# Sync-engine tail of the expert loop: the waits and loads that bring the result planes back

A Trainium2 kernel in raw Bass, reviewed for correctness before it was run.

## The reference

~~~python
import jax, jax.numpy as jnp
from jax import lax
import numpy as np
D_MODEL = 1024
BATCH = 1
SEQ = 512
DEPTH = 1
D_MIX = D_MODEL
GDN_HEADS = 4
GDN_DK = 128
GDN_DV = 128
GDN_QK = GDN_HEADS * GDN_DK
GDN_V = GDN_HEADS * GDN_DV
GDN_CONV = 4
GDN_CHUNK = 64
CF_CH = D_MIX - GDN_V
CF_KERNEL = 31
N_EXPERTS = 32
TOP_K = 4
D_FF = D_MODEL
SWIGLU_LIMIT = 7.0
SWIGLU_ALPHA = 1.702
MOE_BLOCK = 128
NORM_EPS = 1e-6
OFF_Q = 0
OFF_K = OFF_Q + GDN_QK
OFF_V = OFF_K + GDN_QK
OFF_Z = OFF_V + GDN_V
OFF_B = OFF_Z + GDN_V
OFF_A = OFF_B + GDN_HEADS
OFF_CF = OFF_A + GDN_HEADS
IN_COLS = OFF_CF + 2 * CF_CH
kernel_name = "hybrid_gdn_conformer_moe_block"
def _rmsnorm(x, w):
    xf = x.astype(jnp.float32)
    y = xf * lax.rsqrt(jnp.mean(xf * xf, axis=-1, keepdims=True) + NORM_EPS)
    return (y * w.astype(jnp.float32)).astype(x.dtype)
def _layernorm(x, w, b):
    xf = x.astype(jnp.float32)
    mu = jnp.mean(xf, axis=-1, keepdims=True)
    xc = xf - mu
    y = xc * lax.rsqrt(jnp.mean(xc * xc, axis=-1, keepdims=True) + NORM_EPS)
    return (y * w.astype(jnp.float32) + b.astype(jnp.float32)).astype(x.dtype)
def _gated_rmsnorm(o, w, z):
    of = o.astype(jnp.float32)
    y = of * lax.rsqrt(jnp.mean(of * of, axis=-1, keepdims=True) + NORM_EPS) * w.astype(jnp.float32)
    return (y * jax.nn.silu(z.astype(jnp.float32))).astype(z.dtype)
def _l2norm(t):
    return t * lax.rsqrt(jnp.sum(t * t, axis=-1, keepdims=True) + NORM_EPS)
def _causal_dwconv(x, w):
    width, ch = w.shape
    return lax.conv_general_dilated(
        x, w[:, None, :].astype(x.dtype), window_strides=(1,), padding=[(width - 1, 0)],
        dimension_numbers=("NWC", "WIO", "NWC"), feature_group_count=ch)
def _chunked_gated_delta_rule(q, k, v, g, beta):
    f32 = jnp.float32
    b, s, h, dk = q.shape
    dv = v.shape[-1]
    c = GDN_CHUNK
    n = s // c
    q = q.astype(f32) * (dk ** -0.5)
    k, v, g, beta = k.astype(f32), v.astype(f32), g.astype(f32), beta.astype(f32)
    def chunks(t):
        return t.reshape(b, n, c, h, -1).transpose(0, 3, 1, 2, 4)
    q, k, v = chunks(q), chunks(k), chunks(v)
    g = g.reshape(b, n, c, h).transpose(0, 3, 1, 2)
    beta = beta.reshape(b, n, c, h).transpose(0, 3, 1, 2)
    g = jnp.cumsum(g, axis=-1)
    causal = jnp.tril(jnp.ones((c, c), dtype=bool))
    strict = jnp.tril(jnp.ones((c, c), dtype=bool), k=-1)
    diff = g[..., :, None] - g[..., None, :]
    decay = jnp.exp(jnp.where(causal, diff, -jnp.inf))
    kb = k * beta[..., None]
    vb = v * beta[..., None]
    a_strict = jnp.where(strict, jnp.einsum("bhncd,bhnmd->bhncm", kb, k) * decay, 0.0)
    lower = jnp.eye(c, dtype=f32) + a_strict
    rhs = jnp.concatenate([vb, kb * jnp.exp(g)[..., None]], axis=-1)
    sol = lax.linalg.triangular_solve(lower, rhs, left_side=True, lower=True, unit_diagonal=True)
    u_val = sol[..., :dv]
    w_key = sol[..., dv:]
    intra = jnp.einsum("bhncd,bhnmd->bhncm", q, k) * decay
    q_dec = q * jnp.exp(g)[..., None]
    k_tail = k * jnp.exp(g[..., -1:] - g)[..., None]
    g_tot = jnp.exp(g[..., -1])
    xs = tuple(jnp.moveaxis(t, 2, 0) for t in (u_val, w_key, q_dec, k_tail, intra, g_tot))
    def step(state, inp):
        u_c, w_c, qd_c, kt_c, in_c, gt_c = inp
        v_new = u_c - jnp.einsum("bhcd,bhde->bhce", w_c, state)
        o_c = jnp.einsum("bhcd,bhde->bhce", qd_c, state) + jnp.einsum("bhcm,bhme->bhce", in_c, v_new)
        state = state * gt_c[..., None, None] + jnp.einsum("bhcd,bhce->bhde", kt_c, v_new)
        return state, o_c
    state0 = jnp.zeros((b, h, dk, dv), f32)
    _, o = lax.scan(step, state0, xs)
    return o.transpose(1, 0, 3, 2, 4).reshape(b, s, h, dv)
def _moe(xn, w_router, b_router, w_gate_up, b_gate_up, w_down, b_down):
    b, s, d = xn.shape
    t = b * s
    xt = xn.reshape(t, d)
    logits = (xt @ w_router + b_router).astype(jnp.float32)
    top_val, top_idx = lax.top_k(logits, TOP_K)
    gates = jax.nn.softmax(top_val, axis=-1)
    p = t * TOP_K
    e_flat = top_idx.reshape(p).astype(jnp.int32)
    tok_flat = jnp.arange(p, dtype=jnp.int32) // TOP_K
    g_flat = gates.reshape(p)
    order = jnp.argsort(e_flat)
    e_s, tok_s, g_s = e_flat[order], tok_flat[order], g_flat[order]
    counts = jnp.bincount(e_s, length=N_EXPERTS).astype(jnp.int32)
    padded = ((counts + MOE_BLOCK - 1) // MOE_BLOCK) * MOE_BLOCK
    start = jnp.cumsum(counts) - counts
    pend = jnp.cumsum(padded)
    pstart = pend - padded
    dest = pstart[e_s] + (jnp.arange(p, dtype=jnp.int32) - start[e_s])
    n_blocks = -(-p // MOE_BLOCK) + N_EXPERTS
    rows = n_blocks * MOE_BLOCK
    row_tok = jnp.full((rows,), t, jnp.int32).at[dest].set(tok_s)
    row_gate = jnp.zeros((rows,), jnp.float32).at[dest].set(g_s)
    blk_start = jnp.arange(n_blocks, dtype=jnp.int32) * MOE_BLOCK
    blk_exp = jnp.minimum(jnp.searchsorted(pend, blk_start, side="right"), N_EXPERTS - 1)
    x_pad = jnp.concatenate([xt, jnp.zeros((1, d), xt.dtype)], axis=0)
    xb = x_pad[row_tok].reshape(n_blocks, MOE_BLOCK, d)
    def expert_block(args):
        x_blk, e = args
        hid = x_blk @ w_gate_up[e] + b_gate_up[e]
        gate, up = hid[:, :D_FF], hid[:, D_FF:]
        gate = jnp.minimum(gate, SWIGLU_LIMIT)
        up = jnp.clip(up, -SWIGLU_LIMIT, SWIGLU_LIMIT)
        glu = gate * jax.nn.sigmoid(SWIGLU_ALPHA * gate)
        return ((up + 1.0) * glu) @ w_down[e] + b_down[e]
    yb = lax.map(expert_block, (xb, blk_exp))
    weighted = yb.reshape(rows, d).astype(jnp.float32) * row_gate[:, None]
    y = jax.ops.segment_sum(weighted, row_tok, num_segments=t + 1)[:t]
    return y.astype(xn.dtype).reshape(b, s, d)
def setup_inputs(seed: int = 0) -> dict:
    key = jax.random.key(seed)
    ks = jax.random.split(key, 20)
    f32 = jnp.float32
    nrm = lambda k, shape, sc: jax.random.normal(k, shape, f32) * sc
    return {
        "x": jax.random.normal(ks[0], (BATCH, SEQ, D_MODEL), f32),
        "attn_norm_w": 1.0 + nrm(ks[1], (DEPTH, D_MODEL), 0.02),
        "w_in": nrm(ks[2], (DEPTH, D_MODEL, IN_COLS), D_MODEL ** -0.5),
        "gdn_conv_w": nrm(ks[3], (DEPTH, GDN_CONV, 2 * GDN_QK + GDN_V), GDN_CONV ** -0.5),
        "gdn_a_log": jnp.log(jax.random.uniform(ks[4], (DEPTH, GDN_HEADS), f32, 1.0, 16.0)),
        "gdn_dt_bias": nrm(ks[5], (DEPTH, GDN_HEADS), 0.1),
        "gdn_norm_w": 1.0 + nrm(ks[6], (DEPTH, GDN_DV), 0.02),
        "cf_dw_w": nrm(ks[7], (DEPTH, CF_KERNEL, CF_CH), CF_KERNEL ** -0.5),
        "cf_dw_b": nrm(ks[8], (DEPTH, CF_CH), 0.02),
        "cf_ln_w": 1.0 + nrm(ks[9], (DEPTH, CF_CH), 0.02),
        "cf_ln_b": nrm(ks[10], (DEPTH, CF_CH), 0.02),
        "w_out": nrm(ks[11], (DEPTH, D_MIX, D_MODEL), D_MIX ** -0.5),
        "ffn_norm_w": 1.0 + nrm(ks[12], (DEPTH, D_MODEL), 0.02),
        "w_router": nrm(ks[13], (DEPTH, D_MODEL, N_EXPERTS), D_MODEL ** -0.5),
        "b_router": nrm(ks[14], (DEPTH, N_EXPERTS), 0.01),
        "w_gate_up": nrm(ks[15], (DEPTH, N_EXPERTS, D_MODEL, 2 * D_FF), D_MODEL ** -0.5),
        "b_gate_up": nrm(ks[16], (DEPTH, N_EXPERTS, 2 * D_FF), 0.02),
        "w_down": nrm(ks[17], (DEPTH, N_EXPERTS, D_FF, D_MODEL), D_FF ** -0.5),
        "b_down": nrm(ks[18], (DEPTH, N_EXPERTS, D_MODEL), 0.02),
        "final_norm_w": 1.0 + nrm(ks[19], (D_MODEL,), 0.02),
    }
def reference(x, attn_norm_w, w_in, gdn_conv_w, gdn_a_log, gdn_dt_bias, gdn_norm_w,
              cf_dw_w, cf_dw_b, cf_ln_w, cf_ln_b, w_out, ffn_norm_w, w_router, b_router,
              w_gate_up, b_gate_up, w_down, b_down, final_norm_w):
    b, s, _ = x.shape
    for l in range(DEPTH):
        h = _rmsnorm(x, attn_norm_w[l])
        proj = h @ w_in[l]
        qkv = jax.nn.silu(_causal_dwconv(proj[..., OFF_Q:OFF_Z], gdn_conv_w[l]))
        q = _l2norm(qkv[..., :GDN_QK].astype(jnp.float32).reshape(b, s, GDN_HEADS, GDN_DK))
        k = _l2norm(qkv[..., GDN_QK:2 * GDN_QK].astype(jnp.float32).reshape(b, s, GDN_HEADS, GDN_DK))
        v = qkv[..., 2 * GDN_QK:].reshape(b, s, GDN_HEADS, GDN_DV)
        z = proj[..., OFF_Z:OFF_B].reshape(b, s, GDN_HEADS, GDN_DV)
        beta = jax.nn.sigmoid(proj[..., OFF_B:OFF_A].astype(jnp.float32))
        g = -jnp.exp(gdn_a_log[l].astype(jnp.float32)) * jax.nn.softplus(
            proj[..., OFF_A:OFF_CF].astype(jnp.float32) + gdn_dt_bias[l].astype(jnp.float32))
        o = _chunked_gated_delta_rule(q, k, v, g, beta)
        out_a = _gated_rmsnorm(o, gdn_norm_w[l], z).reshape(b, s, GDN_V)
        cf = proj[..., OFF_CF:]
        u = cf[..., :CF_CH] * jax.nn.sigmoid(cf[..., CF_CH:])
        u = _causal_dwconv(u, cf_dw_w[l]) + cf_dw_b[l]
        u = jax.nn.silu(_layernorm(u, cf_ln_w[l], cf_ln_b[l]))
        mix = jnp.concatenate([out_a.astype(x.dtype), u.astype(x.dtype)], axis=-1)
        x = x + mix @ w_out[l]
        x = x + _moe(_rmsnorm(x, ffn_norm_w[l]), w_router[l], b_router[l],
                     w_gate_up[l], b_gate_up[l], w_down[l], b_down[l])
    return _rmsnorm(x, final_norm_w)
_drawn_inputs = setup_inputs
def setup_inputs(seed=0):
    import zlib
    import numpy as np
    out = dict(_drawn_inputs(seed))
    spreads = {}
    factors = {'gdn_dt_bias': 4.383, 'b_gate_up': 5.714, 'b_down': 6.606, 'final_norm_w': 2.831}
    for name, (base, spread) in spreads.items():
        noise = np.random.default_rng([zlib.crc32(name.encode()), seed]).standard_normal(out[name].shape)
        drawn = base * np.exp(spread * noise) if base else spread * noise
        out[name] = __import__('jax').numpy.asarray(drawn.astype(out[name].dtype))
    for name, factor in factors.items():
        out[name] = (out[name] * factor).astype(out[name].dtype)
    return out
~~~

## The kernel before

This version passed the check below.

Parts that the change does not touch are left out, as marked.

~~~python
from contextlib import ExitStack
import concourse.bass as bass
from concourse import mybir
F32 = mybir.dt.float32
I32 = mybir.dt.int32
BF16 = mybir.dt.bfloat16
ALU = mybir.AluOpType
ACT = mybir.ActivationFunctionType
AX_X = mybir.AxisListType.X
P = 128
CHUNK = 64
TOP_K = 4
EPS = 1e-6
LIMIT = 7.0
ALPHA = 1.702
GROUP = 32
GROUPS = 4
CAP = GROUP * GROUPS
STAGES = 4
MID = 16
def block_kernel(nc, x, attn_norm_w, w_in, gdn_conv_w, gdn_a_log, gdn_dt_bias, gdn_norm_w, cf_dw_w, cf_dw_b,
                 cf_ln_w, cf_ln_b, w_out, ffn_norm_w, w_router, b_router, w_gate_up, b_gate_up, w_down,
                 b_down, final_norm_w, out):
    _, SEQ, D = x.shape
    H = gdn_a_log.shape[1]
    DK = gdn_norm_w.shape[1]
    QK = H * DK
    CF = cf_dw_w.shape[2]
    TAPS = cf_dw_w.shape[1]
    CONV = gdn_conv_w.shape[1]
    E = w_router.shape[2]
    T = SEQ // P
    KC = D // P
    CT = CF // P
    TH = T * H
    HALF = D // 2
    QD = D // 4
    PAD = TAPS - 1
    OFF_Z = 3 * QK
    OFF_BA = OFF_Z + QK
    OFF_CF = OFF_BA + 2 * H
    SLOT = 2 * D
    NR_ROWS = SEQ
    PAST = 4 * SEQ
    PADS = TOP_K * PAST
    ROUNDS_MAX = -(-SEQ // CAP)
# ... lines 47 to 51 left out
    with ExitStack() as ctx:
        def sb(name, cols, dt=F32):
            return ctx.enter_context(nc.sbuf_tensor(name, [P, cols], dt))
        def sem(name):
            return ctx.enter_context(nc.semaphore(name))
# ... lines 57 to 101 left out
        HS = T * CHUNK
# ... lines 103 to 127 left out
        LEVELS = [1, 2, 4, 8, 16, 32]
# ... lines 129 to 148 left out
        PT = take(CT, 52)
# ... lines 150 to 173 left out
        S = view(sqbuf, 0, H, P)
# ... lines 175 to 182 left out
        GT = vbuf[0:E, :]
# ... lines 184 to 189 left out
        sg = view(zrows, 0, GROUPS, KC * GROUP)
        u2 = view(zrows, CAP * 8, GROUPS, KC * GROUP)
        g2 = view(intra, 0, GROUPS, KC * GROUP)
        actT = view(intra, CAP * 8, GROUPS, KC * GROUP)
        yb = view(rows, 0, GROUPS, QD)
        y_end = view(wq, CAP * 16, GROUPS, QD)
        finw = rows[:, D:2 * D]
        fin = view(hbuf, 0, T, D)
        PLANES = [None, view(dslots, 0, T, D), view(ring, 4 * SLOT, T, D), view(ring, 6 * SLOT, T, D)]
        FIRST_PLANE = [view(convbuf, 0, 2, D), view(qkbuf, 0, 2, D)]
        xT_first = view(sqbuf, 0, GROUPS, KC * GROUP)
        EARLY = {4: rows[:, 0:SLOT], 5: wq[:, SLOT:2 * SLOT]}
        bank = [ctx.enter_context(nc.psum_tensor(f"bank{i}", [P, 512], F32)) for i in range(8)]
        xn_dram = nc.dram_tensor("xn_rows", [NR_ROWS, D], F32, kind="Internal").ap()
        y_dram = nc.dram_tensor("y_rows", [TOP_K * NR_ROWS, D], F32, kind="Internal").ap()
        xn_q = xn_dram.rearrange("r (j n) -> (r j) n", j=4)
        y_q = y_dram.rearrange("r (j n) -> (r j) n", j=4)
        x_in = [sem(f"x_in{t}") for t in range(T)]
        tile_in = [sem(f"tile_in{t}") for t in range(T)]
        slot_in = [sem(f"slot_in{i}") for i in range(12)]
        param_in, gate_in, bias_in, late_in, wr_in = (sem(n) for n in
                                                      ("param_in", "gate_in", "bias_in", "late_in", "wr_in"))
        early_in, first_in = sem("early_in"), sem("first_in")
        plane_in = [sem(f"plane_in{k}") for k in range(TOP_K - 1)]
        last_out, scattered_last = sem("last_out"), sem("scattered_last")
        added = sem("added")
        xn_out = [sem(f"xn_out{i}") for i in range(2)]
        act_self, dve_self, pool_self = sem("act_self"), sem("dve_self"), sem("pool_self")
        consts_ready, masks_ready = sem("consts_ready"), sem("masks_ready")
        params_turned, params_ready, bias_turned, bias_ready = (sem(n) for n in (
            "params_turned", "params_ready", "bias_turned", "bias_ready"))
        rstdx_ready, xs_ready, x_turned, h_act, h_dve = (sem(n) for n in (
            "rstdx_ready", "xs_ready", "x_turned", "h_act", "h_dve"))
        ab_done, ab_copied, ab_turned, g_ready, gsum_done, gc_ready = (sem(n) for n in (
            "ab_done", "ab_copied", "ab_turned", "g_ready", "gsum_done", "gc_ready"))
        cnt_read = sem("cnt_read")
        ab_dve, ab_act, ga_ready, fold_ready = sem("ab_dve"), sem("ab_act"), sem("ga_ready"), sem("fold_ready")
        proj_done, proj_act, proj_dve = (sem(n) for n in ("proj_done", "proj_act", "proj_dve"))
        conv_ready, tanh_ready, silu_ready, sq_ready = (sem(n) for n in (
            "conv_ready", "tanh_ready", "silu_ready", "sq_ready"))
        ssum_done, rs_ready, norm_ready = sem("ssum_done"), sem("rs_ready"), sem("norm_ready")
        gcb_done, kk_done, qk_done, kv_turned = (sem(n) for n in ("gcb_done", "kk_done", "qk_done", "kv_turned"))
        diff_ready, dec_ready, dmask_ready, egb_ready = (sem(n) for n in (
            "diff_ready", "dec_ready", "dmask_ready", "egb_ready"))
        a_ready, in_ready, kv_ready, qd_ready = (sem(n) for n in ("a_ready", "in_ready", "kv_ready", "qd_ready"))
        p_done, p_ready, xx_done, xx_ready = (sem(n) for n in ("p_done", "p_ready", "xx_done", "xx_ready"))
        uw_done, uw_ready = sem("uw_done"), sem("uw_ready")
        cacc_ready, mean_done, xc_ready, csq_ready, var_done, crs_ready, cy_ready, cth_ready, cmix_ready = (
            sem(n) for n in ("cacc_ready", "mean_done", "xc_ready", "csq_ready", "var_done", "crs_ready",
                             "cy_ready", "cth_ready", "cmix_ready"))
        ws_done, vn_ready, su_done, s_ready, o_done, o_copied = (sem(n) for n in (
            "ws_done", "vn_ready", "su_done", "s_ready", "o_done", "o_copied"))
        osq_ready, oss_ready, ors_ready, mix_ready, mix_turned, mixT_ready = (sem(n) for n in (
            "osq_ready", "oss_ready", "ors_ready", "mix_ready", "mix_turned", "mixT_ready"))
        op_done, x2_ready, rstd2_ready, xn_ready, xn_turned, xnT_ready = (sem(n) for n in (
            "op_done", "x2_ready", "rstd2_ready", "xn_ready", "xn_turned", "xnT_ready"))
        lgT_done, lgT_copied, lg_done, mx_ready, ex_ready, gate_ready = (sem(n) for n in (
            "lgT_done", "lgT_copied", "lg_done", "mx_ready", "ex_ready", "gate_ready"))
        pos_done, route_ready = sem("pos_done"), sem("route_ready")
        gm_ready, tg_ready, xnT_half = sem("gm_ready"), sem("tg_ready"), sem("xnT_half")
        gt_done, gt_copied, bd_done, acc_ready = (sem(n) for n in ("gt_done", "gt_copied", "bd_done", "acc_ready"))
        hot_ready, idx_done, idx_ready, gathered, xt_ready = (sem(n) for n in (
            "hot_ready", "idx_done", "idx_ready", "gathered", "xt_ready"))
        gu_used, hid_ready, g2_ready, sg_ready, act_ready = (sem(n) for n in (
            "gu_used", "hid_ready", "g2_ready", "sg_ready", "act_ready"))
        d_used, y_ready, scattered, y_last = sem("d_used"), sem("y_ready"), sem("scattered"), sem("y_last")
        d_last = sem("d_last")
        g2_last, sg_last, act_last = sem("g2_last"), sem("sg_last"), sem("act_last")
        fss_ready, fin_ready, pool_step, landed = (sem(n) for n in ("fss_ready", "fin_ready", "pool_step",
                                                                    "landed"))
        router_ready, rows_known = sem("router_ready"), sem("rows_known")
        norm_halved, csum_ready = sem("norm_halved"), sem("csum_ready")
        class Own:
            def __init__(self, eng, s):
                self.eng, self.s, self.n = eng, s, 0
            def mark(self, ins):
                ins.then_inc(self.s, 1)
                self.n += 1
            def settle(self):
                self.eng.wait_ge(self.s, self.n)
        TILES = [("cf", i // 2, i % 2) for i in range(2 * CT)]
        TILES += [("qkv", i // 3, i % 3) for i in range(3 * H)]
        TILES += [("z", t, 0) for t in range(T)]
        NT = len(TILES)
        Q0 = 2 * CT
        Z0 = Q0 + 3 * H
        CF_A, CF_B = OFF_CF, OFF_CF + CF
        UNITS = [CF_A, CF_B, CF_A + 256, CF_B + 256, 0, QK, 2 * QK, 256, QK + 256, 2 * QK + 256]
        UNIT_OF = {}
        for i in range(2 * CT):
            UNIT_OF[i] = (2 * (i // 4) + i % 2, (i // 2) % 2)
        for i in range(3 * H):
            UNIT_OF[Q0 + i] = (4 + 3 * (i // 6) + i % 3, (i // 3) % 2)
        NU = len(UNITS) + 2
        LAST_TILE = {}
        for i, (u, _) in UNIT_OF.items():
            LAST_TILE[u] = max(LAST_TILE.get(u, 0), i)
        LAST_TILE[NU - 2] = LAST_TILE[NU - 1] = NT - 1
        GDN_STEPS = 16
        XX_STEPS = 2 * len(LEVELS) - 1
        PER_SLOT = [5, 5, 6]
        def gdn_of(s):
            if s < Q0 + 4 or s >= Q0 + 4 + 3 * H:
                return None, []
            h, k = divmod(s - Q0 - 4, 3)
            a = sum(PER_SLOT[:k])
            return h, list(range(a, a + PER_SLOT[k]))
        def unit_ap(u):
            return view(ring, (u % 8) * SLOT, KC, 256) if u < NU - 2 else view(ring, (u % 8) * SLOT, 4, 512)
        def tokens_left(engine, i):
            return engine.value_load(left[0:1, bass.ds(i, 1)], min_val=0, max_val=SEQ)
        def visits_less_two(engine):
            return engine.value_load(n_iter[0:1, 0:1], min_val=E - 2, max_val=E * ROUNDS_MAX - 2)
        def bank_of(s):
            return bank[s % 3] if s < Z0 else bank[(s - Z0) % 2]
        MEAN_BANK = bank[2]
        MEAN_AT, VAR_AT = Z0, Z0 + 1
        PAIRS = [(bank[0], bank[1]), (bank[2], bank[7])]
        BIAS_PAIR = (bank[6], bank[7])
        block = ctx.enter_context(nc.Block())
        @block.sync
        def _(sp):
            sp.dma_start(xr[:, 0, :], x2d[0:P, :]).then_inc(x_in[0], 16)
            for i, v in enumerate((cf_dw_b, cf_ln_w, cf_ln_b)):
                sp.dma_start(prow[TAPS + i:TAPS + i + 1, :], v).then_inc(param_in, 16)
            sp.dma_start(prow[34:46, :], gdn_conv_w[0].rearrange("w (s c) -> (w s) c", s=3)).then_inc(param_in, 16)
            sp.dma_start(prow[46:48, :], attn_norm_w.rearrange("o (r c) -> (o r) c", r=2)).then_inc(param_in, 16)
            sp.dma_start(prow[48:50, :], ffn_norm_w.rearrange("o (r c) -> (o r) c", r=2)).then_inc(param_in, 16)
            for u in range(NU):
                if u >= 8:
                    sp.wait_ge(proj_done, LAST_TILE[u - 8] + 1)
                if u < NU - 2:
                    src = win[:, :, UNITS[u]:UNITS[u] + 256]
                else:
                    c = 4 * (u - NU + 2)
                    src = win[:, c:c + 4, OFF_Z:OFF_Z + QK]
                sp.dma_start(unit_ap(u), src).then_inc(slot_in[u % 8], 16)
            for i in range(4):
                sp.wait_ge(proj_done, LAST_TILE[4 + i] + 1)
                sp.dma_start(view(ring, (4 + i) * SLOT, 2, D), wout[:, 2 * i:2 * i + 2, :]).then_inc(
                    slot_in[4 + i], 16)
            def rows_of(e, c):
                return w_gate_up[0, e].rearrange("(p c) n -> p c n", c=KC)[:, c, :]
            def gate_up(i, c):
                src = w_gate_up[0, i % E].rearrange("(p c) n -> p c n", c=KC)[:, c:c + 2, :]
                sp.dma_start(view(ring, c * SLOT, 2, SLOT), src).then_inc(slot_in[c], 16)
            def down_rows(e, u, n=2):
                return w_down[0, e].rearrange("(p c) n -> p c n", c=KC)[:, 2 * u:2 * u + n, :]
            def down_pair(i, u):
                e = i % E if i is not None else E - 2
                sp.dma_start(view(dslots, u * SLOT, 4, D), down_rows(e, u, 4)).then_inc(slot_in[8 + u], 16)
            def down(i, u):
                e = i % E if i is not None else E - 2
                sp.dma_start(view(dslots, u * SLOT, 2, D), down_rows(e, u)).then_inc(slot_in[8 + u], 16)
            sp.wait_ge(proj_done, NT)
            for t in range(T):
                sp.dma_start(x2[:, t, :], x2d[t * P:(t + 1) * P, :]).then_inc(tile_in[t], 16)
            for c in (0, 2):
                gate_up(0, c)
            sp.wait_ge(cmix_ready, CT)
            down(0, 0)
            sp.wait_ge(su_done, 2 * T)
            for c in (4, 5):
                sp.dma_start(EARLY[c], rows_of(0, c)).then_inc(early_in, 16)
            sp.wait_ge(op_done, T)
            gate_up(0, 6)
            for i in range(2):
                sp.wait_ge(xn_out[i], 16 * T // 2)
            gate_up(1, 4)
            sp.wait_ge(first_in, 32)
            sp.wait_ge(gathered, 32)
            down(0, 1)
            down_pair(0, 2)
            sp.wait_ge(route_ready, 1)
            m = visits_less_two(sp)
            for c in (0, 2, 6):
                sp.wait_ge(gu_used, c + 2)
                gate_up(1, c)
            with sp.Fori(2, m + 1) as i:
                for c in range(0, KC, 2):
                    sp.wait_ge(gu_used, (i - 1) * KC + c + 2)
                    gate_up(i, c)
                for u in (0, 2):
                    sp.wait_ge(d_used, (i - 1) * 4 + u + 2)
                    down_pair(i - 1, u)
            def plane(k):
                return y_dram[k * NR_ROWS:(k + 1) * NR_ROWS, :].rearrange("(t p) d -> p t d", p=P)
            for c in range(0, KC, 2):
                if c == 4:
                    sp.wait_ge(landed, m * 16 + 16)
                    for half in range(2):
                        sp.dma_start(FIRST_PLANE[half], plane(0)[:, 2 * half:2 * half + 2, :]).then_inc(plane_in[0], 16)
                    for u in (0, 2):
                        sp.wait_ge(d_used, m * 4 + (u + 2))
                        down_pair(None, u)
                sp.wait_ge(gu_used, m * KC + (c + 2))
                gate_up(E - 1, c)
            for u in range(4):
                sp.wait_ge(gu_used, m * KC + (KC + u + 1))
                sp.dma_start(view(ring, u * SLOT, 2, D), down_rows(E - 1, u)).then_inc(slot_in[u], 16)
            sp.wait_ge(d_used, m * 4 + 8)
            sp.wait_ge(landed, m * 16 + 32)
            sp.dma_start(PLANES[1], plane(1)).then_inc(plane_in[1], 16)
            sp.wait_ge(gu_used, m * KC + 2 * KC)
            sp.wait_ge(scattered, m * (16 * GROUPS) + 16 * GROUPS)
            sp.dma_start(PLANES[2], plane(2)).then_inc(plane_in[2], 16)
            sp.wait_ge(scattered_last, 16 * GROUPS)
            for t in range(T):
                sp.dma_start(PLANES[3][:, t, :], plane(3)[:, t, :]).then_inc(tile_in[t], 16)
            for t in range(T):
                sp.wait_ge(fin_ready, t + 1)
                sp.dma_start(out2d[t * P:(t + 1) * P, :], fin[:, t, :]).then_inc(last_out, 16)
            sp.wait_ge(last_out, 16 * T)
        @block.gpsimd
        def _(pool):
            own = Own(pool, pool_self)
            def sel(v, pattern, base, ch, op=ALU.is_ge):
                own.mark(nc.gpsimd.affine_select(out=v, in_=v, compare_op=op, fill=0.0, base=base,
                                                 pattern=pattern, channel_multiplier=ch))
                own.settle()
            own.mark(nc.gpsimd.memset(consts[:, 0:14 * P], 1.0))
            own.mark(nc.gpsimd.memset(lmask1t, 1.0))
            for b in preb:
                own.mark(nc.gpsimd.memset(b[:, 0:CONV - 1], 0.0))
            own.mark(nc.gpsimd.memset(epst, EPS))
            own.mark(nc.gpsimd.memset(zero1, 0.0))
            own.mark(nc.gpsimd.memset(one1, 1.0))
            own.settle()
            nc.gpsimd.affine_select(out=ident, in_=ident, compare_op=ALU.is_equal, fill=0.0, base=0,
                                    pattern=[[-1, P]], channel_multiplier=1).then_inc(consts_ready, 1)
            pool.wait_ge(consts_ready, 1)
            two = lambda v: v.rearrange("p (i w) -> p i w", i=2)
            sel(triu, [[1, P]], 0, -1)
            sel(two(triu), [[-CHUNK, 2], [0, CHUNK]], 0, 1)
            sel(two(blk), [[-CHUNK, 2], [0, CHUNK]], 0, 1)
            sel(two(blk), [[CHUNK, 2], [0, CHUNK]], CHUNK - 1, -1)
            sel(half0, [[0, P]], CHUNK - 1, -1)
            sel(half1, [[0, P]], -CHUNK, 1)
            sel(strict, [[-1, P]], -1, 1)
            sel(two(strict), [[CHUNK, 2], [0, CHUNK]], CHUNK - 1, -1)
            sel(trif, [[1, P]], 0, -1)
            for s in LEVELS[1:]:
                n = P // (2 * s)
                v = lmask[s].rearrange("p (i w) -> p i w", i=n)
                sel(v, [[-2 * s, n], [0, 2 * s]], 0, 1)
                sel(v, [[2 * s, n], [0, 2 * s]], s - 1, -1)
                sel(v, [[0, n], [1, 2 * s]], -s, 0)
            v = lmask1t.rearrange("p (i w) -> p i w", w=2)
            sel(v, [[2, P // 2], [0, 2]], 1, -1)
            sel(v, [[-2, P // 2], [0, 2]], -1, 1)
            sel(v, [[0, P // 2], [-1, 2]], 0, 0)
            def chunks_only(out, full):
                own.mark(nc.gpsimd.tensor_tensor(out, full[:, 0:CHUNK], full[:, CHUNK:P], ALU.add))
            chunks_only(lmask1c, lmask1t)
            for s in LEVELS[1:]:
                chunks_only(lmaskc[s], lmask[s])
            chunks_only(strictc, strict)
            chunks_only(triuc, triu)
            chunks_only(identc, ident)
            own.mark(nc.gpsimd.iota(iota_e, pattern=[[1, E]], base=0, channel_multiplier=0,
                                    allow_small_or_imprecise_dtypes=True))
            own.mark(nc.gpsimd.iota(thr, pattern=[[CAP, ROUNDS_MAX - 1]], base=CAP, channel_multiplier=0,
                                    allow_small_or_imprecise_dtypes=True))
            own.mark(nc.gpsimd.iota(tokp, pattern=[[0, 1]], base=0, channel_multiplier=4,
                                    allow_small_or_imprecise_dtypes=True))
            own.mark(nc.gpsimd.iota(view(slot_no, 0, GROUPS, 4, GROUP),
                                    pattern=[[GROUP, GROUPS], [0, 4], [1, GROUP]], base=1, channel_multiplier=0,
                                    allow_small_or_imprecise_dtypes=True))
            for j in range(4):
                a = GROUP * j
                own.settle()
                own.mark(nc.gpsimd.memset(past[a:a + GROUP, :], float(PADS + j)))
            own.settle()
            nc.gpsimd.memset(ubuf[:, :, 0:PAD], 0.0).then_inc(masks_ready, 1)
            def square(h, part):
                n = 2 * h + part
                pool.wait_ge(silu_ready, 3 * h + part + 1)
                if n >= 2:
                    pool.wait_ge(norm_ready, n - 1)
                src = (qT, kT)[part][h % 2]
                nc.gpsimd.tensor_tensor(sq[n % 2], src, src, ALU.mult).then_inc(sq_ready, 1)
            def mask_decays(h):
                bc = lambda m: m.rearrange("p (o c) -> p o c", o=1).to_broadcast([P, T, CHUNK])
                pool.wait_ge(dec_ready, 2 * h + 1)
                own.mark(nc.gpsimd.tensor_tensor(Dm, Dm, bc(strictc), ALU.mult))
                own.settle()
                nc.gpsimd.tensor_tensor(Dm, Dm, beta[:, :, h:h + 1].to_broadcast([P, T, CHUNK]), ALU.mult
                                        ).then_inc(dmask_ready, 1)
                pool.wait_ge(dec_ready, 2 * h + 2)
                nc.gpsimd.tensor_tensor(DT, DT, bc(triuc), ALU.mult).then_inc(dmask_ready, 1)
            pool.wait_ge(ga_ready, 1)
            for s in range(Q0, NT + 1):
                h, steps = gdn_of(s)
                if 0 in steps:
                    mask_decays(h)
                i = s - 1 - Q0
                if 0 <= i < 3 * H and i % 3 < 2:
                    square(*divmod(i, 3))
                if s == MEAN_AT:
                    pool.wait_ge(cacc_ready, 2)
                    own.mark(nc.gpsimd.tensor_tensor(csum, cacc[:, 0, :], cacc[:, 1, :], ALU.add))
                    own.settle()
                    pool.wait_ge(cacc_ready, 3)
                    nc.gpsimd.tensor_tensor(csum, csum, cacc[:, 2, :], ALU.add).then_inc(csum_ready, 1)
            for t in range(T):
                pool.wait_ge(o_copied, 2 * t + 2)
                if t >= 1:
                    pool.wait_ge(oss_ready, t)
                nc.gpsimd.tensor_tensor(osq, osb[t % 2], osb[t % 2], ALU.mult).then_inc(osq_ready, 1)
            tgv = view(tg, 0, T, E, 6)
            def split(t):
                g, r = Gm[:, t, :], Gr[:, t, :]
                part = lambda k: tgv[:, t, :, k:k + 1].rearrange("p e o -> p (e o)")
                pool.wait_ge(gm_ready, t + 1)
                own.mark(nc.gpsimd.tensor_copy(part(2), g))
                own.settle()
                own.mark(nc.gpsimd.tensor_tensor(r, g, part(2), ALU.subtract))
                own.settle()
                own.mark(nc.gpsimd.tensor_copy(part(3), r))
                own.settle()
                own.mark(nc.gpsimd.tensor_tensor(r, r, part(3), ALU.subtract))
                own.settle()
                nc.gpsimd.tensor_copy(part(4), r).then_inc(tg_ready, 1)
            for t in range(T):
                if t == T - 1:
                    split(t - 1)
                pool.wait_ge(xn_ready, t + 1)
                pool.dma_start(xn_dram[t * P:(t + 1) * P, :], xn[:, t % 2, :]).then_inc(xn_out[t % 2], 16)
                if 1 <= t < T - 1:
                    split(t - 1)
            split(T - 1)
            def fetch_rows(now, numbers, stage, copies):
                nc.gpsimd.tensor_copy(now[:, :], numbers[:, bass.ds(stage * GROUPS, GROUPS)]).then_inc(rows_known, 1)
                pool.wait_ge(rows_known, copies)
                pool.sem_inc(pool_step, 1)
            def gather(g, numbers=idx_in, done=gathered):
                pool.indirect_dma_start(out=xg[:, g, :], out_offset=None, in_=xn_q,
                                        in_offset=bass.IndirectOffsetOnAxis(ap=numbers[:, g:g + 1], axis=0),
                                        bounds_check=PAST - 1, oob_is_err=False).then_inc(done, 16)
            def scatter(g, numbers=idx_out, y=yb, done=scattered):
                pool.indirect_dma_start(out=y_q,
                                        out_offset=bass.IndirectOffsetOnAxis(ap=numbers[:, g:g + 1], axis=0),
                                        in_=y[:, g, :], in_offset=None, bounds_check=PADS - 1,
                                        oob_is_err=False).then_inc(done, 16)
            def idle(k, done):
                pool.dma_start(spare[0:1, k * H:(k + 1) * H], gdn_dt_bias[0:1, :]).then_inc(done, 16)
            def full_or_idle(i, full, empty):
                tokens = tokens_left(pool, i)
                with pool.If(tokens > 2 * GROUP):
                    full(2)
                    with pool.If(tokens > 3 * GROUP):
                        full(3)
                    with pool.Else():
                        empty(3)
                with pool.Else():
                    empty(2)
                    empty(3)
            pool.wait_ge(idx_ready, 1)
            pool.sem_inc(rows_known, 1)
            for i in range(2):
                pool.wait_ge(xn_out[i], 16 * T // 2)
            for g in range(2):
                gather(g, idx, first_in)
            for g in range(2, GROUPS):
                gather(g, idx)
            pool.wait_ge(idx_ready, 2)
            pool.wait_ge(xt_ready, 2)
            fetch_rows(idx_in, idx, 1, 2)
            for g in range(GROUPS):
                gather(g)
            pool.wait_ge(route_ready, 1)
            m = visits_less_two(pool)
            pool.sem_inc(landed, 32)
            pool.wait_ge(idx_ready, 3)
            pool.wait_ge(xt_ready, 3)
            fetch_rows(idx_in, idx, 2, 3)
            for g in range(GROUPS):
                gather(g)
            with pool.Fori(1, m + 1) as i:
                pool.wait_ge(idx_ready, i + 3)
                pool.wait_ge(xt_ready, i + 3)
                pool.sem_inc(pool_step, 1)
                fetch_rows(idx_in, idx, (i + 2) % STAGES, i * 2 + 2)
                for g in range(2):
                    gather(g)
                full_or_idle(i + 2, gather, lambda g: idle(g - 2, gathered))
                pool.wait_ge(y_ready, i + 1)
                pool.sem_inc(pool_step, 1)
                fetch_rows(idx_out, place, (i - 1) % STAGES, i * 2 + 3)
                for g in range(2):
                    scatter(g)
                full_or_idle(i - 1, scatter, lambda g: idle(g, scattered))
                pool.wait_ge(scattered, i * (16 * GROUPS))
                pool.sem_inc(landed, 16)
            fetch_rows(idx_out, place, (E - 2) % STAGES, m * 2 + 4)
            pool.wait_ge(gathered, m * (16 * GROUPS) + (48 * GROUPS - 32))
            pool.sem_inc(pool_step, 1)
            fetch_rows(idx_in, place, (E - 1) % STAGES, m * 2 + 5)
            pool.wait_ge(y_ready, m + 2)
            pool.sem_inc(pool_step, 1)
            for g in range(2):
                scatter(g)
# ... lines 592 to 612 left out
        def _(act):
            own = Own(act, act_self)
            A = nc.scalar.activation
# ... lines 616 to 872 left out
            def visit(i):
                sigmoid_gate(i + 1)
                act.wait_ge(d_used, i * 4 + 4)
                act.wait_ge(landed, i * 16 + 16)
                results((i - 1) % STAGES)
            with act.Fori(1, MID) as i:
# ... lines 879 to 883 left out
            act.wait_ge(d_used, m * 4 + 8)
            act.wait_ge(landed, m * 16 + 32)
            results((E - 2) % STAGES)
            for g in range(GROUPS):
# ... lines 888 to 906 left out
        def _(dve):
            own = Own(dve, dve_self)
            V = nc.vector
# ... lines 910 to 1309 left out
            STEPS_IDX = 4
# ... lines 1311 to 1371 left out
            TURNS = (0, 2, 3, 1)
# ... lines 1373 to 1413 left out
            STEPS_ACT = 2 * GROUPS + 2
            LOOP_OWN = STEPS_IDX + STEPS_ACT
# ... lines 1416 to 1510 left out
        def _(pe):
            M = nc.tensor.matmul
            TR = nc.tensor.transpose
# ... lines 1514 to 1599 left out
            TF = [(t, f) for t in range(T) for f in range(2)]
# ... lines 1601 to 1667 left out
            AT = {0: (1, 3, 5, 7, 8), 5: (2, 4, 5, 7, 8), 10: (1, 2, 4, 5, 7, 8)}
# ... lines 1669 to 2024 left out
_INS = ['x', 'attn_norm_w', 'w_in', 'gdn_conv_w', 'gdn_a_log', 'gdn_dt_bias', 'gdn_norm_w', 'cf_dw_w', 'cf_dw_b',
        'cf_ln_w', 'cf_ln_b', 'w_out', 'ffn_norm_w', 'w_router', 'b_router', 'w_gate_up', 'b_gate_up', 'w_down',
        'b_down', 'final_norm_w']
def kernel(**inputs):
# ... lines 2029 to 2034 left out
    for name in _INS:
        a = _np.ascontiguousarray(inputs[name])
        arrays[f"in_{name}_dram"] = a
        args.append(nc.dram_tensor(f"in_{name}_dram", a.shape, _mybir.dt.from_np(a.dtype), kind="ExternalInput").ap())
    shape = tuple(inputs['x'].shape)
    args.append(nc.dram_tensor("out_0_dram", shape, _mybir.dt.float32, kind="ExternalOutput").ap())
# ... lines 2041 to 2044 left out
~~~

## The change

After the last pair of experts has its weights queued, the sync engine reads planes 1 to 3 of the scattered results back from DRAM into SBUF that the weight slots have given up. The edit puts the wait for landed scatters ahead of the wait for used down-projection slots, before the load of plane 1. The load still starts only once its rows are in DRAM and its SBUF destination is free.

~~~diff
--- before.py
+++ after.py
@@ -386,10 +386,10 @@
                 gate_up(E - 1, c)
             for u in range(4):
                 sp.wait_ge(gu_used, m * KC + (KC + u + 1))
                 sp.dma_start(view(ring, u * SLOT, 2, D), down_rows(E - 1, u)).then_inc(slot_in[u], 16)
+            sp.wait_ge(landed, m * 16 + 32)
             sp.wait_ge(d_used, m * 4 + 8)
-            sp.wait_ge(landed, m * 16 + 32)
             sp.dma_start(PLANES[1], plane(1)).then_inc(plane_in[1], 16)
             sp.wait_ge(gu_used, m * KC + 2 * KC)
             sp.wait_ge(scattered, m * (16 * GROUPS) + 16 * GROUPS)
             sp.dma_start(PLANES[2], plane(2)).then_inc(plane_in[2], 16)
~~~

## The check

The check is the build for the chip, then a run in the instruction-level simulator with its race detector on. The run must end, and the outputs must be finite and agree with the reference within bounds. The ways it can end:

A. it passes
B. a data race: two accesses to the same memory (SBUF, PSUM or DRAM) that nothing orders, a PSUM bank conflict among them
C. a semaphore race: a wait that different increments can meet, or an increment or clear that is not ordered with a wait and can change what the wait sees
D. deadlock or hang: instructions wait on each other for ever, whether the build finds the cycle, the simulator stops, or the run times out
E. NaN or inf turns up in an output or on the way
F. wrong values: finite, but they differ from the reference by more than the check allows
G. a read of memory that was never written or still holds another tile's data, or an access out of bounds
H. the build refuses the kernel: no space, an operand or instruction that the hardware rules do not allow, or a check of the builder such as low-precision accumulation
I. the chip stops the program with an error

## The review, before the run

The edit exchanges two adjacent waits on one in-order queue. Before it, the sync engine waits `d_used >= m * 4 + 8`, then `landed >= m * 16 + 32`, then issues `sp.dma_start(PLANES[1], plane(1))`. After it, the same thresholds stand in the other order. No DMA, increment or clear lies between them.

**Destination of plane 1.** `PLANES[1]` is `view(dslots, 0, T, D)`, which is 4 x 1024 columns, or two `SLOT`s. `down_pair(None, 0)` filled those columns with the first half of expert E-2's down rows.
- The scalar engine's `visit(i)` waits `d_used >= i * 4 + 4` before `results((i - 1) % STAGES)`, so visit j is finished at 4j + 8.
- E-2 is visit m, so it is finished at 4m + 8, exactly the threshold that remains.
- That wait covers the tensor engine's reads. Those reads need the earlier weight load to have completed, so it also covers the DMA's write. It still precedes the plane load.

**Source of plane 1.** `landed` starts with `pool.sem_inc(landed, 32)` and gains 16 per trip of `Fori(1, m + 1)`, each after `pool.wait_ge(scattered, i * (16 * GROUPS))`.
- After trip m it is 32 + 16m, and visits 0 to m-1 have landed, through expert E-3.
- If planes are in expert order, the second of four experts is at most E-3, so the threshold fits.
- Plane 0 uses `m * 16 + 16`, which is trip m-1 and expert E-4, and agrees with this reading.

**Deadlock.** This is the place that deserves the least trust, because a wait that moves up can block something its producer needs.
- Pool's trip m needs `idx_ready`, `xt_ready` and `y_ready`, and through them weights that this queue loads.
- Everything it could need from this queue was issued earlier: `down_pair(None, u)`, all four `gate_up(E - 1, c)` and the four `down_rows(E - 1, u)` transfers.
- The instructions held back by the new first wait are the `d_used` wait, which produces nothing, and the later waits, plane loads and output stores, which were held by `landed` before as well.
- The queue leaves the pair when both conditions hold, in either order. No new edge enters the wait graph.

**Semaphore race.** In the code shown, `landed` is raised only by Pool's ordered `sem_inc` instructions.
- `d_used` is a counter of slot uses. Its increments lie in omitted tensor-engine code that the change does not touch.
- Both waits are "at least", and neither semaphore is cleared in the visible code. Any later increment leaves a passed condition true, so waiting for the other one afterwards loses nothing.
- The happens-before set after the pair is the union of the two producers' histories, the same in both orders.

**Register values.** `m` comes from `visits_less_two(sp)` before the loop and is not rewritten in the visible code. Both expressions are pure functions of it. With m at most 126, `landed` needs at most 2048 and `d_used` 512, the same numbers as before.

**Later loads.** `PLANES[2]` (ring slots 4 and 5) keeps its `gu_used` wait at `m * KC + 2 * KC` and its `scattered` wait. `PLANES[3]` (ring slots 6 and 7) still follows `scattered_last`. Both come after the exchanged pair, so they inherit both conditions as before.

**Other users of the semaphores.** The scalar engine waits on the same two values before `results((E - 2) % STAGES)`. Waits consume nothing, so it is unaffected.

**PSUM, numerics, shapes, bounds, fresh memory.** No compute instruction, access pattern, dtype or allocation changes. The same bytes move under the same conditions.

**Build.** The instruction kinds and counts are unchanged, and the waits use forms that already passed. The only timing effect is which of two waits blocks first.

Chances: A 96%, B 1%, C 1%, D 1%, E 0%, F 0.5%, G 0%, H 0.5%, I 0%.

Forecast: A

## The result

The version passed the check.

## An earlier try

An earlier version of this change failed with a data race:

~~~text
RaceCondition: Single-core race (core 0)
WRITE(dslots) without proper synchronization with prior op READ(dslots) which is PE instruction #6573, but this WRITE is only synchronized with PE instructions through #6556. The current op is SDMA packets on HWDGE queue of SP (qSPDynamicHW) engines 0,1,2,3,4,5,6,7,8,9,10,11,12,13,14,15 (#225 on engine 0).
Prior Instruction I-6067 :  PE Matmult out=[dt.float32@bank4_set+256:[[512, 32], [1, 256]]] in=[dt.float32@dslots_set:[[8192, 128], [1, 256]], dt.float32@intra_set+1280:[[2048, 128], [1, 32]]] start_tensor_calc=False stop_tensor_calc=False tile_size=(128, 32) tile_position=(0, 0) 
Current Instruction I-241 :  SP DMACopy wait:S[landed]>=R[SP_tmp_238] out=[dt.float32@dslots_set:[[8192, 128], [1024, 4], [1, 1024]]] in=[dt.float32@y_rows_set+524288:[[1024, 128], [131072, 4], [1, 1024]]] queue=qSPDynamicHW mode=Copy oob_is_err=True cce_op=AluOpType.bypass single_packet=False ant_dge_precooked=True  update:S[plane_in1]+=16
  F
~~~

From that version to this one:

~~~diff
--- before.py
+++ after.py
@@ -382,18 +382,19 @@
                     for u in (0, 2):
                         sp.wait_ge(d_used, m * 4 + (u + 2))
                         down_pair(None, u)
                 sp.wait_ge(gu_used, m * KC + (c + 2))
                 gate_up(E - 1, c)
             for u in range(4):
                 sp.wait_ge(gu_used, m * KC + (KC + u + 1))
                 sp.dma_start(view(ring, u * SLOT, 2, D), down_rows(E - 1, u)).then_inc(slot_in[u], 16)
             sp.wait_ge(landed, m * 16 + 32)
+            sp.wait_ge(d_used, m * 4 + 8)
             sp.dma_start(PLANES[1], plane(1)).then_inc(plane_in[1], 16)
             sp.wait_ge(gu_used, m * KC + 2 * KC)
             sp.wait_ge(scattered, m * (16 * GROUPS) + 16 * GROUPS)
             sp.dma_start(PLANES[2], plane(2)).then_inc(plane_in[2], 16)
             sp.wait_ge(scattered_last, 16 * GROUPS)
             for t in range(T):
                 sp.dma_start(PLANES[3][:, t, :], plane(3)[:, t, :]).then_inc(tile_in[t], 16)
             for t in range(T):
                 sp.wait_ge(fin_ready, t + 1)
~~~

## Why

The change keeps both waits in front of `sp.dma_start(PLANES[1], plane(1))` and only exchanges them. The sync queue runs in order and nothing is issued between them. Both are "at least" waits on counts that no visible line lowers. Whichever comes first, the load starts only when both hold.

**The destination is the riskiest place.** `PLANES[1]` is `view(dslots, 0, T, D)`, columns 0 to 4095 of `dslots`. `down_pair(None, 0)` puts half of expert E-2's down rows there.
- That refill waits `d_used >= m * 4 + 2`, and the loop refills wait `(i - 1) * 4 + u + 2`, so visit j uses its slots from 4j + 4 to 4j + 8.
- The scalar engine agrees: it waits `i * 4 + 4` before `results((i - 1) % STAGES)`.
- E-2 is visit m, so its last use is 4m + 8. `sp.wait_ge(d_used, m * 4 + 8)` is therefore the wait that frees the columns.

**The earlier try decides that this wait is needed.** That version had only `landed` in front of the load. The detector reported the plane write against a matmul that reads 256 columns from the start of `dslots`. The reader is PE instruction #6573, and the write was "only synchronized with PE instructions through #6556".

The counts show why. `landed` reaches 16m + 32 after Pool's trip m, which has waited for the scatters of visits 0 to m-1. The results of visit m-1 need `d_used` at 4m + 4. The four uses of visit m lie beyond that.

The preceding `gu_used` wait, `m * KC + (KC + u + 1)`, did not cover the matmul either, though it counts gate and up uses of visit m+1. That fits a tensor engine that runs gate and up one visit ahead of down; the tensor code is left out.

The step from that version to this one is the single line `sp.wait_ge(d_used, m * 4 + 8)`, and the result is a pass. It passed here after `landed`, and the version before the change passed with it first.

**The source.** Row ranges are guarded by `sp.wait_ge(landed, m * 16 + 32)`. Each 16 of `landed` in the loop follows `pool.wait_ge(scattered, i * (16 * GROUPS))`. That is the full total of the four scatters or idles per trip, with no later one issued yet. If planes follow expert order, the second of four experts is at most E-3, visit m-1 when every expert has one round. Dropping this wait was not run.

**No cycle.** On the sync queue, `down_pair(None, u)`, the four `gate_up(E - 1, c)` and the four `down_rows(E - 1, u)` all stand before the pair. What stands behind it is plane and output traffic. The version before the change passed with the same instructions behind both waits, so both counts arrive without them, in either order.

**Small slips.** A threshold of `m * 4 + 4` would end at visit m-1 and, by these counts, add nothing to `landed`; not run. Placing the `d_used` wait after the DMA would leave the DMA as unprotected as in the earlier try; not run.

**Not settled.** The matmul's visit is deduced from the refill's wait, not printed. Where `d_used` is raised, how plane numbers are assigned, and the case of extra rounds lie in omitted lines. Whether the new order changes the run time is not shown.

## On a chip

No run on a chip is shown. The pass covers order as the simulator models it. The DMA page of the Trainium skill says that a DMA reading what an earlier DMA wrote is safe only after the full completion count, which the code's `scattered` waits supply; the chip must also deliver each `d_used` increment at matmul completion, and the lines that attach it are left out.

## The review in hindsight

The forecast was right. The deciding step was "E-2 is visit m, so it is finished at 4m + 8, exactly the threshold that remains", joined to the observation that no DMA, increment or clear lies between the two waits. The earlier try bears it out: with that threshold gone and `landed` kept, the plane load raced with a matmul reading `dslots`.

The review also separated the two roles correctly, with `d_used` guarding the destination and `landed` guarding the source. It did not compute how far `landed` alone carries the tensor engine, which is 4m + 4 by the counts. The verdict did not need it, because both waits were kept.

The argument about planes in expert order was left conditional, since the assignment is in omitted lines. That condition is the same before and after the change, so it could not alter the outcome. No real flaw.

## What to carry to other kernels

When two adjacent waits on one in-order queue are exchanged, check that nothing is issued between them, that both are "at least" waits on counts that are not lowered, and that both producers can proceed without what stands behind the pair. Removing one is a different change. A wait that shows a load's source is ready may say nothing about its destination, so count for each wait the last reader it covers: here `landed` stopped a visit short, and the run without `d_used` raced.
